# A change to a kernel

A Trainium2 kernel in raw Bass. Each change is traced through the code before it is run; then its result is given, and at the end why.

## The inputs

From the reference program:

~~~python
D_MODEL = 1024
BATCH = 1
SEQ = 512
DEPTH = 1
EPS = 1e-6
D_MIX = D_MODEL
HG_HEADS = 4
HG_DK = 128
HG_DV = 128
HG_WIDTH = HG_HEADS * HG_DV
HG_CHUNK = 64
NSA_HEADS = 8
NSA_KV_GROUPS = 2
NSA_HD = 64
NSA_WIDTH = NSA_HEADS * NSA_HD
NSA_KV = NSA_KV_GROUPS * NSA_HD
CMP_BLOCK = 32
CMP_STRIDE = 16
CMP_HIDDEN = 256
SEL_BLOCK = 64
N_SEL = 16
WINDOW = 512
Q_BLOCK = 128
ROPE_THETA = 10000.0
N_EXPERTS = 64
TOP_K = 8
N_GROUPS = 8
TOPK_GROUPS = 4
EXPERT_HIDDEN = 256
SHARED_HIDDEN = 256
ROUTED_SCALE = 2.5
EXPERT_BLOCK = 128
IN_SPLITS = (HG_WIDTH,) * 4 + (NSA_WIDTH,) + (NSA_KV,) * 6 + (3 * NSA_HEADS,)
IN_COLS = 4 * HG_WIDTH + NSA_WIDTH + 6 * NSA_KV + 3 * NSA_HEADS
DEPTH_2 = 2
HEAD_DIM = 64
N_Q_HEADS = 8
N_KV_HEADS = 2
ATTN_WIDTH = N_Q_HEADS * HEAD_DIM
KV_WIDTH = N_KV_HEADS * HEAD_DIM
LRU_HEADS = 4
LRU_WIDTH = LRU_HEADS * HEAD_DIM
CONV_GROUPS = 4
CONV_WIDTH = CONV_GROUPS * HEAD_DIM
MIX_WIDTH = ATTN_WIDTH + LRU_WIDTH + CONV_WIDTH
WINDOW_2 = 128
def setup_inputs(seed=0):
    out = dict(first_inputs(seed))
    for name, value in second_inputs(seed + 1).items():
        if name != "x":
            out[name + "_2"] = value
    return out
def setup_inputs(seed=0):
    import zlib
    import numpy as np
    out = dict(_drawn_inputs(seed))
    spreads = {}
    factors = {'norm1_g': 2.745,
     'hg_norm_g': 5.719,
     'cmp_pos_k': 8.0,
     'cmp_b1_k': 44.363,
     'cmp_b1_v': 43.662,
     'attn_sinks_2': 3.595,
     'lru_gate_a_b_2': 25.472,
     'lru_gate_x_b_2': 8.0,
     'g_final_2': 8.108,
     'cmp_pos_v': 6.705,
     'norm2_g': 3.924}
    for name, (base, spread) in spreads.items():
        noise = np.random.default_rng([zlib.crc32(name.encode()), seed]).standard_normal(out[name].shape)
        drawn = base * np.exp(spread * noise) if base else spread * noise
        out[name] = __import__('jax').numpy.asarray(drawn.astype(out[name].dtype))
    for name, factor in factors.items():
        out[name] = (out[name] * factor).astype(out[name].dtype)
    return out
~~~

## The kernel

This version passes the check below. Parts that the changes do not touch are left out, as marked.

~~~python
from contextlib import ExitStack, contextmanager
import numpy as np
import concourse.bass as bass
from concourse import mybir
F32 = mybir.dt.float32
F32R = mybir.dt.float32r
I32 = mybir.dt.int32
U32 = mybir.dt.uint32
BF16 = mybir.dt.bfloat16
ACT = mybir.ActivationFunctionType
ALU = mybir.AluOpType
AX = mybir.AxisListType
P = 128
S = 512
D = 1024
KD = D // P
TT = S // P
EPS = 1e-6
HEADS = 4
N_CMP, CMP_STRIDE, CMP_BLOCK = 31, 16, 32
E, TOPK, GROUPS, TOPG = 64, 8, 8, 4
EH = 256
BLK = 128
# ... lines 24 to 26 left out
FT = 22
# ... lines 28 to 31 left out
VEC_COLS = [
# ... lines 33 to 42 left out
    out, at = {}, 0
# ... lines 44 to 50 left out
    def __init__(self, eng, sem, base=0):
        self.eng, self.sem, self.base, self.n = eng, sem, base, 0
# ... lines 53 to 56 left out
def in_pairs(eng, n, body, first=0):
    if n // 2 > first:
        with eng.Fori(first, n // 2) as r:
            body(r, 0)
            body(r, 1)
    if n % 2:
        body(n // 2, 0)
class Modulation:
    CHUNK = 1024
    def __init__(self, k, w, at, c, b, out, ps, wk=None, slots=2, acc=None, name=""):
        self.nc, self.w, self.at, self.c, self.b, self.out, self.ps, self.ones = k.nc, w, at, c, b, out, ps, k.ones
        self.slots = slots
        self.wk = k.sb("mod_rows", [P, slots, self.CHUNK])[:] if wk is None else wk
        self.acc, self.ca = k.sb("mod_sum", [P, self.CHUNK])[:] if acc is None else acc, k.sb(f"mod{name}_c", [P, KD])
        self.loaded = [k.sem(f"mod{name}_loaded{s}") for s in range(slots)]
        self.c_ready, self.summed, self.turned = (k.sem(f"mod{name}_{x}") for x in ("c_ready", "rows_summed", "turned"))
# ... lines 73 to 77 left out
    def load(self, dma, g, pieces):
        for i in pieces:
            dma.wait_ge(self.summed, KD * g + i + 1)
            dma.dma_start(self.wk[:, i % self.slots, :],
                          self.w[bass.ds(g + self.at, 1), i * P:(i + 1) * P, :].rearrange("a p n -> (a p) n"))\
                .then_inc(self.loaded[i % self.slots], 16)
# ... lines 84 to 93 left out
    def reduce(self, pe, g):
        pe.wait_ge(self.summed, KD * g + KD + self.slots)
        for i in range(self.CHUNK // P):
            mm = self.nc.tensor.matmul(self.ps[:, i:i + 1], self.acc[:, i * P:(i + 1) * P], self.ones[:, 0:1], start=True, stop=True)
        mm.then_inc(self.turned, 1)
# ... lines 99 to 101 left out
        at = n * self.at
        return self.nc.vector.tensor_tensor(self.out[:, bass.ds(n * g + at, n)], self.ps[:, 0:n], self.b[:, bass.ds(n * g + at, n)], ALU.add)
LOG_EXP = "natural_log_exp_and_others"
class Weights:
    def __init__(self, k):
        self.k, self.nc = k, k.nc
        self.raw, self.high, self.low = (k.sb(n, [P, 2, 2 * D], dt) for n, dt in (("raw", F32), ("high", F32R), ("low", F32R)))
        self.loaded = [k.sem(f"loaded{s}") for s in range(2)]
        self.high_done, self.low_done, self.used = k.sems("high_done low_done used")
        self.base = 0
# ... lines 112 to 120 left out
    def split_high(self, act, r, s):
        n, q = 2 * r + s, self.slot(s)
        act.wait_ge(self.loaded[q], 16 * (r + (self.base + s) // 2 + 1))
        if not (isinstance(n, int) and self.base + n < 2):
            act.wait_ge(self.used, n + self.base - 1)
        self.nc.scalar.activation(self.high[:, q], self.raw[:, q], ACT.Copy).then_inc(self.high_done, 1)
    def split_low(self, dve, r, s):
        q = self.slot(s)
        dve.wait_ge(self.high_done, 2 * r + (s + self.base + 1))
        self.nc.vector.tensor_tensor(self.low[:, q], self.raw[:, q], self.high[:, q].bitcast(F32), ALU.subtract)\
            .then_inc(self.low_done, 1)
# ... lines 132 to 138 left out
    def part(self, s, c):
        return self.high[:, self.slot(s), c], self.low[:, self.slot(s), c]
class Root:
    def __init__(self, k, g, scale, sq, ps, made, name="root"):
        self.k, self.nc, self.g, self.scale, self.sq, self.ps, self.made = k, k.nc, g, scale, sq, ps, made
        self.squared, self.paired, self.summed, self.logged, self.rooted = (
            k.sem(f"{name}_{x}") for x in ("squared", "paired", "summed", "logged", "rooted"))
    def before(self, dve):
        if self.scale is None:
            self.nc.vector.tensor_copy(self.k.pre[:], self.g)
        else:
            self.nc.vector.scalar_tensor_tensor(out=self.k.pre[:], in0=self.scale, scalar=1.0, in1=self.g, op0=ALU.add, op1=ALU.mult)
    def square(self, act, n):
        if n == 0:
            self.nc.scalar.preload_act_table_set(LOG_EXP)
        act.wait_ge(self.made, n + 1)
        self.nc.scalar.activation(self.sq[n], self.k.xT[:, n, :], ACT.Square).then_inc(self.squared, 1)
    def pair(self, dve, j):
        dve.wait_ge(self.squared, 2 * j + 2)
        self.nc.vector.tensor_tensor(self.sq[2 * j], self.sq[2 * j], self.sq[2 * j + 1], ALU.add).then_inc(self.paired, 1)
# ... lines 159 to 165 left out
    def root(self, act):
        act.wait_ge(self.summed, 5)
# ... lines 168 to 181 stand in the diff
            for u, bank in enumerate(banks):
                w = part(k, u)
                mm(bank, w[0], high[:, k, :], start=k == 0, stop=False)
                mm(bank, w[1], high[:, k, :], start=False, stop=False)
        last = []
# ... lines 187 to 196 left out
    def vector(self, dve):
        for n in range(KD):
            self.nc.vector.scalar_tensor_tensor(out=self.xn[n], in0=self.k.xT[:, n, :], scalar=self.k.pre[:, n:n + 1],
                                                in1=self.k.rstd[:], op0=ALU.mult, op1=ALU.mult).then_inc(self.xn_ready, 1)
        for n in range(KD):
            dve.wait_ge(self.high_done, n + 1)
            self.nc.vector.scalar_tensor_tensor(out=self.parts[1][:, n, :], in0=self.xn[n], scalar=self.shift[:, n:n + 1],
# ... lines 204 to 216 stand in the diff
                     self.t["exp_gu"][bass.ds(e, 1), :, j * KD // 2:(j + 1) * KD // 2, :].rearrange("a p k n -> (a p) k n"))\
# ... lines 218 to 224 left out
    def split_high(self, nc, act, r, s, j):
        act.wait_ge(self.up_in[s][j], 16 * (r + 1))
        nc.scalar.activation(self.high[:, j].rearrange("p k n -> p (k n)"), self.raw[:, s, j], ACT.Copy).then_inc(self.w_high, 1)
    def split_low(self, nc, dve, r, s, j):
        dve.wait_ge(self.w_high, 4 * r + 2 * s + j + 1)
        nc.vector.tensor_tensor(self.low[:, j].rearrange("p k n -> p (k n)"), self.raw[:, s, j],
                                self.high[:, j].rearrange("p k n -> p (k n)").bitcast(F32), ALU.subtract).then_inc(self.w_low, 1)
# ... lines 232 to 238 left out
        self.vals, self.late = k.sb("vals", [P, TT, 11, E], BF16), k.sb("late", [P, 2, TT, 11], BF16)
        self.sum = k.sb("sum", [P, TT, 11])
        self.block, self.is_here, self.of_block = k.sb("block", [P, TT, E]), k.sb("is_here", [P, TT, E], BF16), k.sb("of_block", [P, TT, 11, E], BF16)
# ... lines 242 to 244 left out
        self.picked, self.at = k.sb("picked", [P, TT, E]), k.sb("at", [P, TT * E + E])
        self.ps = k.psum("table", 1)
# ... lines 247 to 250 left out
        at = 2 * r + (s - E)
# ... lines 252 to 265 left out
        shape = [P, TT, BLK]
# ... lines 267 to 287 left out
class Kernel:
    def __init__(self, nc, t):
        self.nc, self.t = nc, t
        sb = nc.alloc_sbuf_tensor
        self.xT = sb("xT", [P, KD, S], F32)
        self.vec = sb("vec", [P, NVEC], F32)
        self.con = sb("con", [P, NCON], F32)
        self.ones = sb("ones", [P, P], F32)
        self.eps = sb("eps", [P, 1], F32)
        self.mod_first, self.mod_all = sb("mod", [P, 48], F32), sb("mod_all", [P, 144], F32)
        self.mod = self.mod_first
        self.pre = sb("pre", [P, KD], F32)
        self.decay = sb("decay", [P, 4], F32)
        self.lb, self.oml = sb("lb", [P, HEADS], F32), sb("oml", [P, HEADS], F32)
        self.rstd = sb("rstd", [P, S], F32)
        self.stages = 0
        self.h_rows = nc.dram_tensor("h_rows", (S, D), F32).ap()
        self.y_rows = nc.dram_tensor("y_rows", (S * TOPK, D), F32).ap()
    @contextmanager
    def stage(self, name):
        self.stages += 1
        self.tag = f"{name}{self.stages}_"
        with self.nc.cleanup_on_exit():
            yield
    def sem(self, name):
        return self.nc.alloc_semaphore(self.tag + name)
    def sems(self, names):
        return [self.sem(n) for n in names.split()]
    def sb(self, name, shape, dt=F32):
        return self.nc.alloc_sbuf_tensor(self.tag + name, shape, dt)
    def psum(self, name, banks):
        return self.nc.alloc_psum_tensor(self.tag + name + "_psum", [P, banks, S], F32)
    def v(self, name, a=0, b=None):
        lo, hi = VEC[name]
        return self.vec[:, lo + a:(hi if b is None else lo + b)]
# ... lines 323 to 325 left out
    def start(self, next_w):
        nc, t, w = self.nc, self.t, self.weights
        SLOTS, CH = 4, Modulation.CHUNK
        with self.stage("start"):
            wk, acc, ca = self.sb("wk", [P, SLOTS, 2, CH]), self.sb("acc", [P, 2, CH]), self.sb("ca", [P, KD])
            sq, ps = self.sb("sq", [P, KD, S]), self.psum("ps", 2)
# ... lines 332 to 339 left out
                    def rows(k):
                        if k >= SLOTS:
                            sp.wait_ge(summed, k - SLOTS + 1)
                        sp.dma_start(wk[:, k % SLOTS], t["w_ada"][0:2, k * P:(k + 1) * P, :].rearrange("a p n -> p a n"))\
                            .then_inc(loaded[k % SLOTS], 16)
# ... lines 345 to 355 left out
                def _(pool):
                    nc.gpsimd.memset(self.eps[:], EPS).then_inc(ones_done, 1)
                    nc.gpsimd.memset(self.ones[:], 1.0).then_inc(ones_done, 1)
# ... lines 359 to 428 left out
    def parts(self, name):
        with self.nc.sbuf_tensor(f"h_high_{name}", [P, KD, S], F32R) as high, \
                self.nc.sbuf_tensor(f"h_low_{name}", [P, KD, S], F32R) as low:
            yield high, low
    def mm3(self, out, w, x, start, stop):
        mm = self.nc.tensor.matmul
# ... lines 435 to 450 stand in the diff
        next_g, next_scale, next_w = then
        with self.stage("ffn"):
            with nc.sbuf_tensor(self.tag + "scratch", [P, 2 * FT, S], F32) as scratch:
                pass
            hid_high, hid_low = self.sb("hid_high", [P, FT, S], F32R), self.sb("hid_low", [P, FT, S], F32R)
            sg = self.sb("sg", [P, 2, S])
# ... lines 457 to 460 left out
            if beside:
                at = CON["cos"][0]
                wk = self.con[:, at:at + 2 * Modulation.CHUNK].rearrange("p (s n) -> p s n", s=2)
                acc = scratch[:, 2 * FT - 2:2 * FT, :].rearrange("p n t -> p (n t)")
                rounds, mod = beside[1], self.second_mod(beside[0], ps[:, 7, :], wk, acc)
# ... lines 466 to 471 stand in the diff
                    def up(r, s):
                        w.load(sp, 2 * r + s, s, w_gu[bass.ds(2 * r + s, 1)].rearrange("a p k n -> (a p) (k n)"))
# ... lines 474 to 492 left out
                def _(pe):
                    def up_piece(s, bank, k):
                        c = slice((2 * k + bank) * P, (2 * k + bank + 1) * P)
                        return self.mm3(ps[:, 2 * s + bank, :], w.part(s, c), (h[0][:, k, :], h[1][:, k, :]),
                                        start=k == 0, stop=k == KD - 1)
# ... lines 498 to 505 stand in the diff
                        w.ready(pe, r, s)
                        pe.wait_ge(hid_done, 2 * r + s + 1)
                        for bank, sem in ((0, gate_ps), (1, w.used)):
                            for k in range(KD):
                                mm = up_piece(s, bank, k)
                            mm.then_inc(sem, 1)
                    def down_piece(r, s, a, n, **flags):
                        x = [t_[:, bass.ds(4 * r + 2 * s + a, 1), :].rearrange("p a t -> p (a t)") for t_ in (hid_high, hid_low)]
                        return self.mm3(ps[:, n, :], w.part(s, slice(a * D + n * P, a * D + (n + 1) * P)), x, **flags)
                    def down(r, s, first=False):
# ... lines 516 to 521 stand in the diff
                        w.ready(pe, FT // 2 + r, s)
                        for n in range(KD):
# ... lines 524 to 526 left out
                            if n in (4, 6):
# ... lines 528 to 534 stand in the diff
                        up(1, 0)
                        up(1, 1)
                        mod.reduce(pe, 0)
                        with pe.Fori(1, rounds) as g:
                            for r in (2 * g, 2 * g + 1):
# ... lines 540 to 546 stand in the diff
                    down(0, 1)
                    with pe.Fori(1, HALF // 2) as r:
                        down(r, 0)
# ... lines 550 to 561 stand in the diff
                    split(ALL // 2, 0)
                @block.scalar
                def _(act):
                    act.sem_inc(hid_low_done, 2)
                    def split(r, s):
                        w.split_high(act, r, s)
                    def finish(r, s):
# ... lines 569 to 571 left out
                        nc.scalar.activation(sg[:, s, :], ps[:, 2 * s, :], ACT.Silu).then_inc(silu_done, 1)
# ... lines 573 to 579 stand in the diff
                        root.square(act, n)
                    root.root(act)
# ... lines 582 to 590 left out
                def _(dve):
# ... lines 592 to 604 left out
                    if beside:
                        mod.free(dve)
                        def beside_round(g, again=True):
                            for piece, r in ((0, 2 * g), (4, 2 * g + 1)):
# ... lines 609 to 612 left out
                                finish(r, 1)
                                split(r + 1, 1)
# ... lines 615 to 621 stand in the diff
                    if next_w:
# ... lines 623 to 633 left out
    def first_mixer(self):
        nc, t, xT = self.nc, self.t, self.xT
        with ExitStack() as ctx:
# ... lines 637 to 640 left out
            with nc.sbuf_tensor("first_high", [P, KD, S], F32R) as hh, nc.sbuf_tensor("first_low", [P, KD, S], F32R) as hl:
# ... lines 642 to 647 left out
            wg, wgh, wgl = (self.sb(n, [P, KD, 24], dt) for n, dt in (("wg", F32), ("wg_high", F32R), ("wg_low", F32R)))
# ... lines 649 to 684 left out
            PIECE = [0, 1, 2, 3, 4, 5, 6, 7, 10, 13, 14, 15, 16]
            RAW = {8: ("k", 0), 9: ("k", 1), 11: ("v", 0), 12: ("v", 1)}
            OUT = 17
# ... lines 688 to 714 left out
            with nc.Block() as block:
# ... lines 716 to 756 left out
                def _(pe):
                    mm, turn_tile = nc.tensor.matmul, nc.tensor.transpose
                    ident = self.c("ident")
                    def free(name):
                        if misc[name]:
                            pe.wait_ge(misc_free, misc[name])
                        return bank(MISC)
# ... lines 764 to 770 stand in the diff
                        w.ready(pe, 0, n)
# ... lines 772 to 1030 left out
                    for n in range(KD):
                        out(n, OUT + 3, 6, stop=True).then_inc(out_done, 1)
                        if n in (4, 6):
# ... lines 1034 to 1040 stand in the diff
                    def split(n, tiles=0, outs=0):
                        act.wait_ge(w.loaded[n % 2], 16 * (n // 2 + 1))
                        if tiles:
                            act.wait_ge(tile_done, tiles)
# ... lines 1045 to 1409 left out
    def second_mixer(self, layer, then):
        nc, t, xT, w = self.nc, self.t, self.xT, self.weights
        SLABS, OUTS = IN_TILES_2 // 2, KD // 2
        ALL = SLABS + OUTS
        next_g, next_scale, next_w = then
        STEPS, FIRST = 2 * TT, IN_TILES_2 - 2 * TT
        gate = self.mod[:, 40:48]
        with ExitStack() as ctx:
# ... lines 1418 to 1453 left out
            with nc.Block() as block:
# ... lines 1455 to 1465 left out
                def _(pe):
# ... lines 1467 to 1473 stand in the diff
                        w.ready(pe, 0, n)
# ... lines 1475 to 1570 left out
                    mm.then_inc(w.used, 1)
                    w.ready(pe, 0, SLABS + 3)
                    for n in range(KD):
                        out(n, SLABS + 3, 2, stop=True).then_inc(out_done, 1)
                        if n in (4, 6):
# ... lines 1576 to 1582 stand in the diff
                    def split(n):
                        if 2 <= n < SLABS + 2:
                            act.wait_ge(tile_done, 2 * n - 2)
                            act.sem_inc(w.used, 1)
# ... lines 1587 to 1663 left out
                def _(dve):
# ... lines 1665 to 1766 left out
                    for n in range(KD):
# ... lines 1768 to 1770 left out
                        v.scalar_tensor_tensor(out=xT[:, n, :], in0=ps[:, out_bank[n], :], scalar=gate[:, n:n + 1], in1=xT[:, n, :],
                                               op0=ALU.mult, op1=ALU.add).then_inc(added, 1)
# ... lines 1773 to 1823 stand in the diff
            out = self.sb("out", [P, KD, S])
            normed, stored = self.sems("normed stored")
            with nc.Block() as block:
                @block.vector
                def _(dve):
                    for n in range(KD):
                        nc.vector.scalar_tensor_tensor(out=out[:, n, :], in0=xT[:, n, :], scalar=self.pre[:, n:n + 1], in1=self.rstd[:],
                                                       op0=ALU.mult, op1=ALU.mult).then_inc(normed, 1)
                @block.sync
                def _(sp):
                    for n in range(KD):
# ... lines 1835 to 1854 stand in the diff
        shift = self.mod[:, 24:32]
        with self.stage("route"):
            xn = self.sb("xn", [P, 4, S])
            rows = weights.raw[:, 1, 0:2].rearrange("p j n -> p (j n)").rearrange("p (c n) -> p c n", c=TT)
# ... lines 1859 to 1872 left out
            LOGITS, SCORES, PLACES, FOUR = 0, 1, 2, 3
# ... lines 1874 to 1878 left out
            with nc.Block() as block:
# ... lines 1880 to 1893 left out
                def _(pe):
# ... lines 1895 to 1902 left out
                    def gate_up(i, ks):
                        for k in ks:
# ... lines 1905 to 1911 stand in the diff
                        m = mm(ps[0:E, LOGITS, :], wr[:, k, :], hT[:, k, :], start=k == 0, stop=k == KD - 1)
# ... lines 1913 to 2078 left out
    def experts(self, xg, gathered, late_expert, block_expert, used_pairs, weights, tables):
# ... lines 2080 to 2082 left out
        H = KD // 2
        expert_column = nc.dram_tensor("expert_column", (1, P), I32).ap()
        with self.stage("experts"):
# ... lines 2086 to 2089 left out
            sg, hx, ht, y = self.sb("sg", [P, 2, EH]), self.sb("hx", [P, 2, EH]), self.sb("ht", [P, 2, EH]), self.sb("y", [P, 2, D])
# ... lines 2091 to 2126 left out
            with nc.Block() as block:
                @block.sync
                def _(sp):
                    def up(r, s, e):
                        weights.wait_up(sp, r, s)
                        weights.load_up(sp, s, e)
# ... lines 2133 to 2274 left out
                def _(dve):
# ... lines 2276 to 2300 left out
                    def steps(compare):
# ... lines 2302 to 2317 stand in the diff
                def _(sp):
                    sp.dma_start(wd[:], t["sh_dn"]).then_inc(wd_loaded, 16)
# ... lines 2320 to 2332 stand in the diff
                    def add(c, i, out, a, b, j):
                        dve.wait_ge(loaded[c % 2][j], 16 * (c // 2 + 1))
                        if i:
                            dve.wait_ge(summed, 5 * c + i)
                        v.tensor_tensor(out, a, b, ALU.add).then_inc(summed, 1)
# ... lines 2338 to 2366 stand in the diff
                        m.then_inc(up, 1)
                    pe.wait_ge(wd_loaded, 16)
                    pe.wait_ge(hidden, 1)
                    for c in range(TT):
# ... lines 2371 to 2377 stand in the diff
                                pe.wait_ge(loaded[c % 2][TOPK - 1], 16 * (c // 2 + 1))
# ... lines 2379 to 2384 stand in the diff
def pair_groups(w):
# ... lines 2386 to 2437 left out
    at = np.cumsum([0, 512, 512, 512, 512, 512, 128, 128, 128, 128, 128, 128, 24])
# ... lines 2439 to 2441 left out
    a = {"xT": np.ascontiguousarray(i["x"][0].T), "w_ada": chunks(i["w_ada"][0]), "w_in": pair_groups(fm),
         "w_gates": np.ascontiguousarray(ng.reshape(KD, P, 8, 3).transpose(1, 0, 3, 2).reshape(P, KD, 24))}
# ... lines 2444 to 2460 left out
    at = np.cumsum([0, 512, 128, 128, 256, 256, 256, 256, 256])
# ... lines 2462 to 2480 left out
    cols = [vec_cols(vecs[name]) for name, _ in VEC_COLS[:-2]]
    for row in (i["router_bias"][0], i["attn_sinks_2"].reshape(-1)):
# ... lines 2483 to 2486 left out
    return a
# ... lines 2488 to 2496 stand in the diff
                return k.v("g_final"), None, ()
            at, m = 24 * layer + 8 * sub, 24 * sub + 8
            if sub == 1:
                pieces = [t["w_in_2"][layer, n].rearrange("p k n -> p (k n)") for n in range(2)]
# ... lines 2501 to 2510 stand in the diff
def kernel(**inputs):
# ... lines 2512 to 2521 left out
~~~

## The check

Each version is built for the chip and then run in the instruction-level simulator with its race detector on. The run must end, and the outputs must be finite and agree with the reference within bounds. A version can fail by a data race, a semaphore race, a deadlock, NaN or inf, wrong values, a read of memory that it has not written, or a refusal by the build. The simulator fills memory that was never written with NaN and refuses most reads of bytes that still belong to an earlier tile.

## Change 1, to the kernel above

~~~diff
--- before.py
+++ after.py
@@ -168,14 +168,11 @@
         self.nc.scalar.activation(self.k.rstd[:], self.ps, ACT.Ln, bias=self.k.eps[:, 0:1], scale=1.0 / D).then_inc(self.logged, 1)
         act.wait_ge(self.logged, 1)
         self.nc.scalar.activation(self.k.rstd[:], self.k.rstd[:], ACT.Exp, scale=-0.5).then_inc(self.rooted, 1)
-def idle_products(k, pe, bank):
-    k.nc.tensor.matmul(bank, k.ones[:], k.xT[:, 0, :], start=True, stop=True)
 class Apply:
     def __init__(self, k, xn, parts, shift):
         self.k, self.nc, self.xn, self.parts, self.shift = k, k.nc, xn, parts, shift
         self.xn_ready, self.high_done, self.low_done = k.sems("xn_ready h_high h_low")
-    def multiply_first(self, pe, banks, part, idle):
-        idle_products(self.k, pe, idle)
+    def multiply_first(self, pe, banks, part):
         mm, (high, low) = self.nc.tensor.matmul, self.parts
         for k in range(KD):
             pe.wait_ge(self.high_done, k + 1)
@@ -204,13 +201,11 @@
                                                 in1=self.parts[0][:, n, :].bitcast(F32), op0=ALU.add, op1=ALU.subtract)\
                 .then_inc(self.low_done, 1)
 class ExpertWeights:
-    def __init__(self, k):
+    def __init__(self, k, tiles):
         self.t = k.t
-        self.raw = k.sb("raw", [P, 2, 3, 2 * D])
+        self.raw, self.high, self.low = tiles
         self.up_in = [[k.sem(f"up{j}_loaded{s}") for j in range(2)] for s in range(2)]
         self.down_in = [k.sem(f"down_loaded{s}") for s in range(2)]
-        H = KD // 2
-        self.high, self.low = (k.sb(n, [P, 2, H, 2 * EH], F32R) for n in ("high", "low"))
         self.w_high, self.w_low, self.y_done = k.sems("w_high w_low y_done")
     def load_up_half(self, sp, s, e, j):
         sp.dma_start(self.raw[:, s, j].rearrange("p (k n) -> p k n", k=KD // 2),
@@ -435,16 +430,16 @@
         mm(out, w[0], x[0], start=start, stop=False)
         mm(out, w[0], x[1], start=False, stop=False)
         return mm(out, w[1], x[0], start=False, stop=stop)
-    def feed_forward(self, layer, sub, then, beside=None):
+    def feed_forward(self, layer, sub, then, beside=None, late=False):
         nc, m = self.nc, 24 * sub
         w_gu, w_dn = (self.t[f"ffn{1 + sub // 2}_{x}"][layer] for x in ("gu", "dn"))
         with nc.sbuf_tensor(f"sq_f{layer}{sub}", [P, KD, S], F32) as sq:
             pass
         with self.parts(f"f{layer}{sub}") as h:
-            self.gated_layer(h, sq, self.mod[:, m:m + 8], self.mod[:, m + 16:m + 24], w_gu, w_dn, then, beside)
+            self.gated_layer(h, sq, self.mod[:, m:m + 8], self.mod[:, m + 16:m + 24], w_gu, w_dn, then, beside, late)
     def second_mod(self, at, ps, wk, acc):
         return Modulation(self, self.t["w_mod"], at, self.v("c_2"), self.v("b_mod"), self.mod_all[:], ps, wk, acc=acc)
-    def gated_layer(self, h, sq, shift, gate, w_gu, w_dn, then, beside=None):
+    def gated_layer(self, h, sq, shift, gate, w_gu, w_dn, then, beside=None, late=False):
         nc, xT, w = self.nc, self.xT, self.weights
         HALF = FT // 2
         ALL = FT + HALF
@@ -466,6 +461,11 @@
             gate_ps, silu_done, hid_done, hid_seen, hid_high_done, hid_low_done, half_done, out_done, added = self.sems(
                 "gate_products silu_done hidden_done hidden_seen hidden_high_done hidden_low_done half_done out_done added")
             root = Root(self, next_g, next_scale, [sq[:, n, :] for n in range(KD)], ps[:, 0, :], added)
+            if late:
+                late_sum, late_sq = scratch[:, FT - 1, :], (scratch[:, FT - 2, :], scratch[:, 2 * FT - 2, :])
+                late_rstd = sq[:, 0, :]
+                late_squared, late_added, late_summed, late_logged, late_rooted, late_normed = self.sems(
+                    "late_squared late_added late_summed late_logged late_rooted late_normed")
             with nc.Block() as block:
                 @block.sync
                 def _(sp):
@@ -498,8 +498,7 @@
                     def first():
                         w.ready(pe, 0, 0)
                         gates, ups = norm.multiply_first(pe, (ps[:, 0, :], ps[:, 1, :]),
-                                                         lambda k, bank: w.part(0, slice((2 * k + bank) * P, (2 * k + bank + 1) * P)),
-                                                         ps[:, 2, :])
+                                                         lambda k, bank: w.part(0, slice((2 * k + bank) * P, (2 * k + bank + 1) * P)))
                         gates.then_inc(gate_ps, 1)
                         ups.then_inc(w.used, 1)
                     def up(r, s):
@@ -516,6 +515,8 @@
                         w.ready(pe, FT // 2 + r, s)
                         for a in range(2):
                             for n in range(KD):
+                                if late and first and a == 0 and n == 6:
+                                    pe.wait_ge(late_logged, 1)
                                 mm = down_piece(r, s, a, n, start=first and a == 0, stop=False)
                         mm.then_inc(w.used, 1)
                     def last_down(r, s):
@@ -528,7 +529,6 @@
                                 root.sum(pe, n // 2 - 2)
                         for i in (2, 3, 4):
                             root.sum(pe, i)
-                        idle_products(self, pe, ps[:, 1, :])
                     first()
                     up(0, 1)
                     if beside:
@@ -540,7 +540,13 @@
                                 up(r, 0)
                                 up(r, 1)
                             mod.reduce(pe, g)
-                    in_pairs(pe, FT, up, first=max(2 * rounds, 1))
+                    if late:
+                        up(HALF - 1, 0)
+                        pe.wait_ge(late_added, KD)
+                        nc.tensor.matmul(ps[:, 6, :], self.ones[:], late_sum, start=True, stop=True).then_inc(late_summed, 1)
+                        up(HALF - 1, 1)
+                    else:
+                        in_pairs(pe, FT, up, first=max(2 * rounds, 1))
                     pe.wait_ge(hid_done, FT + 2)
                     pe.wait_ge(hid_low_done, FT)
                     down(0, 0, first=True)
@@ -550,12 +556,22 @@
                         down(r, 1)
                     pe.wait_ge(hid_low_done, FT + 2)
                     last_down(HALF // 2, 0)
-                def ahead(eng, split, finish, first):
-                    with eng.Fori(first, HALF) as r:
+                def ahead(eng, split, finish, first, before_last=None, after_last=None):
+                    def up(r):
                         finish(r, 0)
                         split(r + 1, 0)
                         finish(r, 1)
                         split(r + 1, 1)
+                    if before_last:
+                        if first < HALF - 1:
+                            with eng.Fori(first, HALF - 1) as r:
+                                up(r)
+                        before_last()
+                        up(HALF - 1)
+                        after_last()
+                    else:
+                        with eng.Fori(first, HALF) as r:
+                            up(r)
                     with eng.Fori(HALF + 1, ALL // 2) as r:
                         split(r, 0)
                         split(r, 1)
@@ -573,7 +589,20 @@
                     norm.scalar(act)
                     if beside:
                         mod.start(act)
-                    ahead(act, split, finish, 0)
+                    def late_squares():
+                        for n in range(KD):
+                            if n >= 2:
+                                act.wait_ge(late_added, n - 1)
+                            nc.scalar.activation(late_sq[n % 2], xT[:, n, :], ACT.Square).then_inc(late_squared, 1)
+                    def late_root():
+                        r = late_rstd
+                        nc.scalar.preload_act_table_set(LOG_EXP)
+                        act.wait_ge(late_summed, 1)
+                        act.wait_ge(w.used, w.base + FT)
+                        nc.scalar.activation(r, ps[:, 6, :], ACT.Ln, bias=self.eps[:, 0:1], scale=1.0 / D).then_inc(late_logged, 1)
+                        act.wait_ge(late_logged, 1)
+                        nc.scalar.activation(r, r, ACT.Exp, scale=-0.5).then_inc(late_rooted, 1)
+                    ahead(act, split, finish, 0, *((late_squares, late_root) if late else ()))
                     if next_w:
                         split(ALL // 2, 1)
                     for n in range(KD):
@@ -615,7 +644,21 @@
                             mod.finish(dve, g)
                         with dve.Fori(0, rounds) as g:
                             beside_round(g)
-                    ahead(dve, split, finish, 2 * rounds)
+                    def late_sums():
+                        for n in range(KD):
+                            dve.wait_ge(late_squared, n + 1)
+                            if n == 0:
+                                nc.vector.tensor_copy(late_sum, late_sq[0]).then_inc(late_added, 1)
+                            else:
+                                dve.wait_ge(late_added, n)
+                                nc.vector.tensor_tensor(late_sum, late_sum, late_sq[n % 2], ALU.add).then_inc(late_added, 1)
+                    def late_norm():
+                        dve.wait_ge(late_rooted, 1)
+                        for n in range(KD):
+                            nc.vector.scalar_tensor_tensor(out=xT[:, n, :], in0=xT[:, n, :], scalar=self.v("final_g")[:, n:n + 1],
+                                                           in1=late_rstd, op0=ALU.mult, op1=ALU.mult).then_inc(late_normed, 1)
+                        dve.wait_ge(late_normed, KD)
+                    ahead(dve, split, finish, 2 * rounds, *((late_sums, late_norm) if late else ()))
                     nc.vector.tensor_scalar(half[:], gate, 0.5, None, ALU.mult).then_inc(half_done, 1)
                     dve.wait_ge(half_done, 1)
                     root.before(dve)
@@ -764,7 +807,7 @@
                     def first_piece():
                         w.ready(pe, 0, 0)
                         for m in norm.multiply_first(pe, (bank(0), bank(1)),
-                                                     lambda k, u: w.part(0, slice(k * 2 * P + u * P, k * 2 * P + (u + 1) * P)), bank(2)):
+                                                     lambda k, u: w.part(0, slice(k * 2 * P + u * P, k * 2 * P + (u + 1) * P))):
                             m.then_inc(tile_done, 1)
                     def project(i):
                         n, u, at_ = PIECE[i // 2], i % 2, place(i)
@@ -1034,7 +1077,6 @@
                             root.sum(pe, n // 2 - 2)
                     for i in (2, 3, 4):
                         root.sum(pe, i)
-                    idle_products(self, pe, bank(out_bank[1]))
                 @block.scalar
                 def _(act):
                     a = nc.scalar.activation
@@ -1467,7 +1509,7 @@
                     def first_piece():
                         w.ready(pe, 0, 0)
                         for mm in norm.multiply_first(pe, (ps[:, 0, :], ps[:, 1, :]),
-                                                      lambda k, u: w.part(0, slice(k * 2 * P + u * P, k * 2 * P + (u + 1) * P)), ps[:, 2, :]):
+                                                      lambda k, u: w.part(0, slice(k * 2 * P + u * P, k * 2 * P + (u + 1) * P))):
                             mm.then_inc(tile_done, 1)
                     def project(i):
                         n, u = i // 2, i % 2
@@ -1576,7 +1618,6 @@
                             root.sum(pe, n // 2 - 2)
                     for i in (2, 3, 4):
                         root.sum(pe, i)
-                    idle_products(self, pe, ps[:, out_bank[1], :])
                 @block.scalar
                 def _(act):
                     a = nc.scalar.activation
@@ -1773,51 +1814,6 @@
                     dve.sem_inc(w.used, 1)
                     w.split_both(dve, ALL + 1)
         w.base += ALL
-    def between(self, then):
-        nc, xT, w = self.nc, self.xT, self.weights
-        next_g, next_scale, next_w = then
-        with self.stage("between"):
-            sq, ps = self.sb("sq", [P, 2, KD, S]), self.psum("ps", 2)
-            there, normed = self.sems("there normed")
-            roots = [Root(self, g, scale, [sq[:, i, n, :] for n in range(KD)], ps[:, i, :], sem, f"root{i}")
-                     for i, (g, scale, sem) in enumerate(((self.v("final_g"), None, there), (next_g, next_scale, normed)))]
-            with nc.Block() as block:
-                @block.sync
-                def _(sp):
-                    for n in range(2):
-                        w.load(sp, n, n, next_w[n])
-                @block.scalar
-                def _(act):
-                    act.sem_inc(there, KD)
-                    for n in range(KD):
-                        roots[0].square(act, n)
-                    roots[0].root(act)
-                    for n in range(KD):
-                        roots[1].square(act, n)
-                    act.wait_ge(normed, KD)
-                    for n in range(2):
-                        w.split_high(act, 0, n)
-                    roots[1].root(act)
-                @block.tensor
-                def _(pe):
-                    for root in roots:
-                        for i in range(5):
-                            root.sum(pe, i)
-                @block.vector
-                def _(dve):
-                    roots[0].before(dve)
-                    for j in range(3):
-                        roots[0].pair(dve, j)
-                    dve.wait_ge(roots[0].rooted, 1)
-                    for n in range(KD):
-                        nc.vector.scalar_tensor_tensor(out=xT[:, n, :], in0=xT[:, n, :], scalar=self.pre[:, n:n + 1], in1=self.rstd[:],
-                                                       op0=ALU.mult, op1=ALU.mult).then_inc(normed, 1)
-                        if n in (3, 5, 7):
-                            roots[1].pair(dve, (n - 3) // 2)
-                    dve.wait_ge(normed, KD)
-                    roots[1].before(dve)
-                    for n in range(2):
-                        w.split_low(dve, 0, n)
     def store(self):
         nc, xT = self.nc, self.xT
         with self.stage("store"):
@@ -1835,20 +1831,22 @@
                         sp.wait_ge(normed, n + 1)
                         sp.dma_start(self.t["out"][n * P:(n + 1) * P, :], out[:, n, :]).then_inc(stored, 16)
                     sp.wait_ge(stored, 16 * KD)
-    def moe(self):
+    def moe(self, expert_tiles, then):
         nc = self.nc
         with ExitStack() as ctx:
             tile = lambda name, shape, dt=F32: ctx.enter_context(nc.sbuf_tensor(name, shape, dt))
+            even = tile("even_rows", [P, TOPK - 1, D])
+            tile("left", [P, S])
             hid, hT, wg = tile("shared_hid", [P, 2, S]), tile("hT", [P, KD, S]), tile("shared_wg", [P, KD, 2 * EH])
             with self.stage("weights"):
-                weights, tables = ExpertWeights(self), Tables(self)
+                weights, tables = ExpertWeights(self, expert_tiles), Tables(self)
                 block_expert, used_pairs = self.sb("block_expert", [1, P], I32), self.sb("used_pairs", [1, 1], I32)
                 late_expert = self.sb("late_expert", [P, 1], I32)
                 xg = self.sb("xg", [P, 2, D])
                 gathered = [self.sem(f"gathered{s}") for s in range(2)]
                 self.route(hid, hT, wg, xg, gathered, late_expert, used_pairs, weights, tables)
                 self.experts(xg, gathered, late_expert, block_expert, used_pairs, weights, tables)
-            self.combine(hid, hT, wg)
+            self.combine(hid, hT, wg, even, then)
     def route(self, hid, hT, wg, xg, gathered, late_expert, used_pairs, weights, tables):
         nc, xT, t = self.nc, self.xT, self.t
         M = TT * E
@@ -1905,7 +1903,6 @@
                             m = mm(ps[:, FOUR + i, :], wg[:, k, i * P:(i + 1) * P], hT[:, k, :], start=k == 0, stop=k == KD - 1)
                         if ks[-1] == KD - 1:
                             m.then_inc(up, 1)
-                    idle_products(self, pe, ps[:, FOUR, :])
                     pe.wait_ge(wr_loaded, 16)
                     for k in range(KD):
                         pe.wait_ge(h_done, k + 1)
@@ -2302,16 +2299,29 @@
                         return [(2, lambda r, s: split(r, s, 0)), (AHEAD, compare), (1, hidden), (2, copy_x),
                                 (2, lambda r, s: split(r, s, 1)), (0, copy_y), (AHEAD, read)]
                     pipelined(dve, steps(compare), steps(compare_late))
-    def combine(self, hid, hT, wg):
-        nc, xT, gate, t = self.nc, self.xT, self.mod[:, 40:48], self.t
+    def combine(self, hid, hT, wg, even, then):
+        nc, xT, gate, t, w = self.nc, self.xT, self.mod[:, 40:48], self.t, self.weights
+        next_g, next_scale, next_w = then
+        g = self.v("final_g")
+        HALF = TOPK // 2
         with self.stage("combine"):
-            wd, sg = self.sb("shared_wd", [P, 2, D]), self.sb("shared_sg", [P, S])
-            y, sums = self.sb("y", [P, 2, TOPK, D]), self.sb("sums", [P, 2, 2, D])
+            wd = self.sb("shared_wd", [P, 2, D])
+            last, odd, sums = self.sb("last_row", [P, D]), self.sb("odd_rows", [P, HALF, D]), self.sb("sums", [P, 2, 2, D])
+            gain, eps2, red = self.sb("gain", [P, KD]), self.sb("eps2", [P, 1]), self.sb("red", [P, 2, P])
+            sg = sums[:, 1, 1, 0:S]
+            odd_late = wg[:].rearrange("p k n -> p (k n)").rearrange("p (j n) -> p j n", j=HALF)
+            sq = hT
+            def row(c, j):
+                if c % 2:
+                    return odd[:, j, :] if j < HALF else odd_late[:, j - HALF, :]
+                return even[:, j, :] if j < TOPK - 1 else last[:]
             ps = self.psum("ps", 8)
             wd_loaded = self.sem("wd_loaded")
             loaded = [[self.sem(f"loaded{s}_{j}") for j in range(TOPK)] for s in range(2)]
             summed, turned, added, up, silu_done, hidden = self.sems("summed turned added up silu_done hidden")
+            gain_s, gain_done, weighed, reduced, totals, logged, pre_s = self.sems("gain_s gain_done weighed reduced totals logged pre_s")
             out = lambda c, n: ps[:, 2 * c + n // 4, (n % 4) * P:(n % 4 + 1) * P]
+            cols = lambda c: slice(c * P, (c + 1) * P)
             LAST = TT - 1
             with nc.Block() as block:
                 @block.sync
@@ -2320,13 +2330,41 @@
                     for c in range(TT):
                         if c >= 2:
                             sp.wait_ge(turned, c - 1)
+                        if c == LAST:
+                            for n in range(2):
+                                w.load(sp, n, n, next_w[n])
                         for j in range(TOPK):
-                            sp.dma_start(y[:, c % 2, j, :], self.y_rows[j * S + c * P:j * S + (c + 1) * P, :])\
-                                .then_inc(loaded[c % 2][j], 16)
+                            if c == 1 and j == HALF:
+                                sp.wait_ge(up, 2)
+                            sp.dma_start(row(c, j), self.y_rows[j * S + c * P:j * S + (c + 1) * P, :]).then_inc(loaded[c % 2][j], 16)
+                @block.gpsimd
+                def _(pool):
+                    nc.gpsimd.memset(eps2[:], EPS * EPS).then_inc(gain_s, 1)
                 @block.scalar
                 def _(act):
+                    a = nc.scalar.activation
                     act.wait_ge(up, 1)
-                    nc.scalar.activation(sg[:], ps[:, 6, :], ACT.Silu).then_inc(silu_done, 1)
+                    a(sg, ps[:, 6, :], ACT.Silu).then_inc(silu_done, 1)
+                    nc.scalar.preload_act_table_set(LOG_EXP)
+                    act.wait_ge(gain_s, 3)
+                    a(gain[:], gain[:], ACT.Ln).then_inc(gain_done, 1)
+                    act.wait_ge(gain_done, 1)
+                    a(gain[:], gain[:], ACT.Exp, scale=0.5).then_inc(gain_done, 1)
+                    act.wait_ge(gain_done, 2)
+                    act.wait_ge(up, 2)
+                    for c in range(TT):
+                        if c == 2:
+                            for n in range(2):
+                                w.split_high(act, 0, n)
+                        for n in range(KD):
+                            act.wait_ge(added, KD * c + n + 1)
+                            a(sq[:, n, cols(c)], xT[:, n, cols(c)], ACT.Square, scale=gain[:, n:n + 1]).then_inc(weighed, 1)
+                    for i, (src, at) in enumerate(((ps[:, 0, 0:LAST * P], slice(0, LAST * P)), (ps[:, 1, 0:P], cols(LAST)))):
+                        act.wait_ge(totals, i + 1)
+                        r = self.rstd[:, at]
+                        a(r, src, ACT.Ln, bias=eps2[:, 0:1], scale=1.0 / D).then_inc(logged, 1)
+                        act.wait_ge(logged, i + 1)
+                        a(r, r, ACT.Exp, scale=-0.5)
                 @block.vector
                 def _(dve):
                     v = nc.vector
@@ -2338,29 +2376,54 @@
                     def into_x(c):
                         dve.wait_ge(turned, c + 1)
                         for n in range(KD):
-                            o = xT[:, n, c * P:(c + 1) * P]
+                            o = xT[:, n, cols(c)]
                             v.scalar_tensor_tensor(out=o, in0=out(c, n), scalar=gate[:, n:n + 1], in1=o, op0=ALU.mult, op1=ALU.add)\
                                 .then_inc(added, 1)
+                    def reduce(c):
+                        dve.wait_ge(weighed, KD * (c + 1))
+                        v.tensor_reduce(red[:, c, :], sq[:, :, cols(c)].rearrange("p n t -> p t n"), AX.X, ALU.add).then_inc(reduced, 1)
+                    v.tensor_tensor(gain[:], g, g, ALU.mult).then_inc(gain_s, 1)
+                    dve.wait_ge(gain_s, 2)
+                    v.tensor_scalar(gain[:], gain[:], EPS, None, ALU.add).then_inc(gain_s, 1)
+                    v.scalar_tensor_tensor(out=self.pre[:], in0=next_scale, scalar=1.0, in1=next_g, op0=ALU.add, op1=ALU.mult)\
+                        .then_inc(pre_s, 1)
+                    dve.wait_ge(pre_s, 1)
+                    v.tensor_tensor(self.pre[:], self.pre[:], g, ALU.mult)
                     dve.wait_ge(up, 2)
                     dve.wait_ge(silu_done, 1)
-                    v.tensor_tensor(hid[:, 1, :], sg[:], ps[:, 7, :], ALU.mult).then_inc(hidden, 1)
+                    v.tensor_tensor(hid[:, 1, :], sg, ps[:, 7, :], ALU.mult).then_inc(hidden, 1)
                     for c in range(TT):
-                        one, two, rows = sums[:, c % 2, 0, :], sums[:, c % 2, 1, :], lambda j: y[:, c % 2, j, :]
+                        one, two = sums[:, c % 2, 0, :], sums[:, c % 2, 1, :]
+                        if c == 1:
+                            dve.wait_ge(hidden, 1)
                         if c >= 2:
                             dve.wait_ge(turned, c - 1)
                         dve.wait_ge(loaded[c % 2][0], 16 * (c // 2 + 1))
-                        add(c, 0, one, rows(0), rows(1), 1)
-                        add(c, 1, one, one, rows(2), 2)
-                        add(c, 2, one, one, rows(3), 3)
+                        add(c, 0, one, row(c, 0), row(c, 1), 1)
+                        add(c, 1, one, one, row(c, 2), 2)
+                        add(c, 2, one, one, row(c, 3), 3)
                         dve.wait_ge(loaded[c % 2][4], 16 * (c // 2 + 1))
-                        add(c, 3, two, rows(4), rows(5), 5)
-                        add(c, 4, two, two, rows(6), 6)
+                        add(c, 3, two, row(c, 4), row(c, 5), 5)
+                        add(c, 4, two, two, row(c, 6), 6)
+                        if c >= 2:
+                            reduce(c - 2)
                         if c:
                             into_x(c - 1)
+                    w.split_low(dve, 0, 0)
                     into_x(LAST)
+                    w.split_low(dve, 0, 1)
                 @block.tensor
                 def _(pe):
                     mm = nc.tensor.matmul
+                    def total(c):
+                        if c < 2:
+                            pe.wait_ge(reduced, c + 1)
+                            return mm(ps[:, 0, cols(c)], self.ones[:], red[:, c, :], start=True, stop=True)
+                        to = ps[:, 0, cols(c)] if c < LAST else ps[:, 1, 0:P]
+                        for n in range(KD):
+                            pe.wait_ge(weighed, KD * c + n + 1)
+                            m = mm(to, self.ones[:], sq[:, n, cols(c)], start=n == 0, stop=n == KD - 1)
+                        return m.then_inc(totals, 1)
                     for b, i in ((6, 1), (7, 3)):
                         for k in range(KD):
                             m = mm(ps[:, b, :], wg[:, k, i * P:(i + 1) * P], hT[:, k, :], start=k == 0, stop=k == KD - 1)
@@ -2371,7 +2434,7 @@
                         for n in range(KD):
                             for k in range(2):
                                 mm(out(c, n), wd[:, k, n * P:(n + 1) * P], hid[:, k, c * P:(c + 1) * P], start=n % 4 == k == 0, stop=False)
-                        for i, src in enumerate((sums[:, c % 2, 0, :], sums[:, c % 2, 1, :], y[:, c % 2, TOPK - 1, :])):
+                        for i, src in enumerate((sums[:, c % 2, 0, :], sums[:, c % 2, 1, :], row(c, TOPK - 1))):
                             if i < 2:
                                 pe.wait_ge(summed, 5 * c + (3, 5)[i])
                             else:
@@ -2379,6 +2442,10 @@
                             for n in range(KD):
                                 m = mm(out(c, n), src[:, n * P:(n + 1) * P], self.c("ident"), start=False, stop=i == 2 and n % 4 == 3)
                         m.then_inc(turned, 1)
+                        if c >= 2:
+                            total(c - 2)
+                    for c in (2, 3):
+                        total(c)
 def vec_cols(x):
     x = np.asarray(x)
     return np.ascontiguousarray(x.reshape(-1, P).T)
@@ -2488,9 +2555,12 @@
 def build(nc, t):
     k = Kernel(nc, t)
     k.first_mixer()
-    k.moe()
     with ExitStack() as ctx:
         ctx.enter_context(k.stage("stream"))
+        tile = lambda name, shape, dt=F32: nc.sbuf_tensor("expert_" + name, shape, dt)
+        with tile("raw", [P, 2, 3, 2 * D]) as raw, tile("high", [P, 2, KD // 2, 2 * EH], F32R) as high, \
+                tile("low", [P, 2, KD // 2, 2 * EH], F32R) as low:
+            pass
         k.weights = Weights(k)
         def then(layer, sub):
             if layer == 2:
@@ -2501,10 +2571,10 @@
             else:
                 pieces = [t[f"ffn{1 + sub // 2}_gu"][layer, n].rearrange("p k n -> p (k n)") for n in range(2)]
             return k.v("g_norm", at, at + 8), k.mod_all[:, 72 * layer + m:72 * layer + m + 8], pieces
-        k.between(then(0, 0))
+        k.moe((raw, high, low), then(0, 0))
         for layer in range(2):
             k.mod = k.mod_all[:, 72 * layer:72 * layer + 72]
-            k.feed_forward(layer, 0, then(layer, 1), (3, 5) if layer == 0 else (13, 5))
+            k.feed_forward(layer, 0, then(layer, 1), (3, 5) if layer == 0 else (13, 5), late=layer == 0)
             k.second_mixer(layer, then(layer, 2))
             k.feed_forward(layer, 2, then(layer + 1, 0), (8, 5) if layer == 0 else None)
         k.store()
~~~

### Trace

1. Hunks in order.
   - `idle_products` and its calls go. `multiply_first` loses an argument.
   - `ExpertWeights` takes `tiles` for raw, high and low.
   - `gated_layer` gains `late`, with `late_sum = scratch[:, 21]`, `late_sq = scratch[:, 20], scratch[:, 42]`, `late_rstd = sq[:, 0]` and six semaphores.
   - PE gets a ones-product into bank 6 and a wait on `late_logged`. ACT and DVE get `before_last`/`after_last`.
   - `between` goes. `moe` takes tiles and `then`, and reserves `even_rows` and `left`.
   - `combine` is rebuilt: rows in even, odd, last and wg; `sg` in `sums`; `sq = hT`; `gain`, `eps2`, `red`, new semaphores, totals in banks 0 and 1.
   - `build` reserves the expert tiles under `Weights` and passes `late=layer == 0`.

2. Do the combined norm's numbers hold? The removed stage took r1 = (mean x² + eps)^-0.5, scaled x by g·r1, then took r2. The product is 1/sqrt(mean(x²g²) + eps·mean x² + eps²). The new code squares with scale sqrt(g²+EPS), divides by D and adds EPS². That is the same expression. `pre` becomes (1+scale)·next_g·g, which matches h.

3. `gain_s`: the Pool memset and the first DVE product give 2 and the DVE add gives 3. DVE waits for 2, which needs both; ACT waits for 3. No other increment can meet either wait early.

4. Combine buffers.
   - `sg` lies in `sums[:, 1, 1]`. Chunk 1 is the first to write that half and waits `hidden` 1, after DVE has read sg.
   - `odd_late` overlays wg: SP waits `up` 2 before c=1, j=4, after PE's last wg product.
   - `sq` overlays hT: ACT waits `up` 2 before squaring.
   - For c=2 the even rows and `last` are reloaded after `turned` 1, which follows PE's read of `last`; turned 1 also follows all five sums of chunk 0 through `summed` 5.

5. Combine banks. out(0, n) takes banks 0 and 1. `total(0)` on PE waits `reduced` 1, which DVE issues after `into_x(0)`, so bank 0 is evacuated. total(1) waits `reduced` 2. total(2) waits `weighed` 24 and raises totals to 1; ACT then reads bank 0. total(3) goes to bank 1, waits weighed 32 and raises totals to 2. Bank separation holds while ACT reads.

6. Can combine deadlock? ACT at c=2 waits for weight loads. SP issues them at c=3 after `turned` 2, which needs chunk 1's sums and its last row. DVE's reduce(0) at c=2 needs weighed 8, and reduce(1) at c=3 needs 16; ACT gives both before its c=2 splits. No cycle. Those two splits leave `high_done` at 2 with base 0, as the removed stage did.

7. Late path, end of the up phase. Layer 0, sub 0 has beside (3, 5), so rounds = 5 and g=4 covers r = 8, 9. HALF-1 = 10 remains. PE runs up(9,1), `mod.reduce(pe, 4)`, up(10,0), then waits `late_added` 8, multiplies into bank 6 and runs up(10,1). ACT runs its loop for r = 0..9, then `late_squares`, up(10), `late_root`. DVE runs five beside rounds, then `late_sums`.

8. Bank 6: ups take banks 0 to 3 and mod takes 7. The first down product at n=6 waits `late_logged` 1, after ACT's read. ACT reaches `late_root` after finish(10,1), whose products PE issues before any down product. No cycle there. `late_rstd` shares space with the h tiles going by allocation order; ACT waits `w.used` base+22, all ups done, before writing.

9. `late_sum` is row 21, also hid_high[21]. Its product is issued before up(10,1), whose hidden value comes later, so PE's read is complete before that row can be replaced. `late_sq[0]` is row 20; DVE reads it before its finish(10,0).

10. Who else owns row 42? The unchanged line is `acc = scratch[:, 2 * FT - 2:2 * FT, :]`, rows 42 and 43: 1024 columns. `reduce` reads it: `self.acc[:, i * P:(i + 1) * P]` for i = 0..7, and i = 0..3 are exactly row 42. `late_sq[1]` is `scratch[:, 2 * FT - 2, :]`, also row 42. Is ACT's write for n=1 ordered after `mod.reduce(pe, 4)`?

11. ACT's waits: `if n >= 2: act.wait_ge(late_added, n - 1)`, so n=0 and n=1 have none. The preceding printed ACT item is split(10, 1), n=21, waiting `w.used` at 20 + base. The 20th increment comes from up(9,1), after its last up product. `mod.reduce(pe, 4)` comes after that on PE, and its own semaphore is `turned`. Its wait on `summed` only holds PE back further.

12. Could another chain carry `turned` to ACT? DVE meets it in `mod.finish(dve, g)` at the end of beside_round(4), and DVE's first signal after that is in `late_sums`. `late_added` 1 would carry it, but ACT asks for that only at n=2. The weight load of piece 21 depends on splitting piece 19, at r=8, earlier still. ACT's finish(9, 1) has some lines left out, but it can depend only on DVE's finish(9,1) or earlier, since DVE's next step, split(10, 1), needs ACT's split(10, 1), and its signals after mod.finish need ACT's squares. Nothing PE signals between reduce(4) and up(10,0) is awaited in `late_squares`.

13. So ACT's Square into row 42 and PE's eight reads of `acc` in round 4 have no order. The Trainium skill's overview says engines run in parallel and only semaphores order them. The squares usually come after the short products, because a 2048-column split precedes them, but that is timing only. DVE's own later write of hid_low[20] is safe through mod.finish; ACT took over the row with no such wait.

14. Forecast: combine closes on every item checked, and the arithmetic agrees. The one open fault is ACT writing `late_sq[1]` while PE may still be reading the modulation sum of round 4. A race detector should report this as unordered access to SBUF, before any wrong value is compared.

Verdict before the run: it fails with a data race (chance of passing: 10 in 100).

### Result

The version read memory that it had not written, or went out of bounds.

~~~text
RuntimeError: Attempt to read data for sbuf tensor shared_hid (id: 67) accessed memory that's potentially conflicting with
  - expert_low (line 2562, 
~~~

## Trying a fix

The message says that a read of `shared_hid` meets bytes claimed by `expert_low`; its text is cut after line 2562. Per partition, the expert tiles take 48 KiB (`raw`), 16 (`high`) and 16 (`low`), offsets 0 to 80, and are released. `Weights` then takes 3 x 16 = 48 KiB. In `moe`, `even_rows` covers 48 to 76 and the new `left`, `[P, S]`, 76 to 78, so `shared_hid` begins at 78. Its half `hid[:, 0]` shares the last 2 KiB of `expert_low`, and writing the expert parts destroys it before `combine` reads it. The change's padding must reach 80: `left` needs 4 KiB. Enlarging it keeps the intended overlay. Separately, step 13 found that `late_sq[1]` overwrites `acc` unordered; here ACT waits for `late_added` 1 at n=1.

~~~diff
--- before.py
+++ after.py
@@ -592,6 +592,6 @@
                     def late_squares():
                         for n in range(KD):
-                            if n >= 2:
-                                act.wait_ge(late_added, n - 1)
+                            if n:
+                                act.wait_ge(late_added, max(n - 1, 1))
                             nc.scalar.activation(late_sq[n % 2], xT[:, n, :], ACT.Square).then_inc(late_squared, 1)
                     def late_root():
@@ -1837,5 +1837,5 @@
             tile = lambda name, shape, dt=F32: ctx.enter_context(nc.sbuf_tensor(name, shape, dt))
             even = tile("even_rows", [P, TOPK - 1, D])
-            tile("left", [P, S])
+            tile("left", [P, 2, S])
             hid, hT, wg = tile("shared_hid", [P, 2, S]), tile("hT", [P, KD, S]), tile("shared_wg", [P, KD, 2 * EH])
             with self.stage("weights"):
~~~

`shared_hid` now starts at 80 KiB, where `expert_low` ends, and the tables, with the route and expert stages above them, start 116 KiB above the kernel's own tiles, as before the change. `combine` grows by 2 KiB to about 161 above that base, which likely fits. The wait at n=1 follows DVE's copy, after `mod.finish`; that copy needs only the first square, so no cycle arises. A fault in left-out lines or in the accuracy of the combined norm could still show. Chance of passing: 75 in 100.

The patched version passed the check.

The pass confirms the patched version as a whole; it was not run on a chip. The larger `left` cures the overlap for 2 KiB more. The wait orders row 42 if `mod.finish`, partly left out, waits for `turned`; neither hunk was tested alone. The second square no longer overlaps DVE's first copy. ACT could await `turned` itself.

## Why change 1 failed

The deciding rule comes from the allocation order in `build` and `moe`: a tile that must keep its value while early-freed handles are still used must share no byte that is written through them. Here, with the tiles stacked upward over the freed ones, that means that `hid` starts past their end. `hid` is kept from `route` to `combine`, and between them the experts write through those handles. The write of `hid[:, 0]` is among the lines left out; the printed `combine` writes only `hid[:, 1]` and its products read both halves. Before change 1, `ExpertWeights` allocated its own tiles while `hid` was live, so they could not overlap. A chip would be harmed: the shared expert's hidden half would be overwritten, giving wrong values (not run).

The trace in hindsight. No step added up the new reservation. Step 1 noted that `moe` "reserves `even_rows` and `left`" and that "`build` reserves the expert tiles under `Weights`", but step 4, on combine's buffers, checked only waits, on the tiles of `combine`, the even rows, `wg` and `hT`. Where `hid` starts against the end of the freed tiles was never asked. Step 14's "combine closes on every item checked" left out that item.

Steps 10 to 13 named a different fault: ACT's square into row 42 against PE's reads of `acc`. The printed waits support it, but no run shows it: `moe` runs before `feed_forward` and stopped the simulator, and the patched version, which passed, already has the added wait. Step 14 also called it "The one open fault", which was false, and the verdict's data race was not the failure that the run reported.

To carry over. When a change allocates and frees tiles early and reuses their handles later, add up in bytes what is allocated over them afterwards, and check that no tile whose value must survive the reuse shares bytes written through those handles.
